# A change to a kernel

A Trainium2 kernel in raw Bass. Each change is traced through the code before it is run; then its result is given, and at the end why.

## The inputs

From the reference program:

~~~python
D_MODEL = 1024
BATCH = 1
SEQ = 1024
DEPTH = 2
N_HEADS_A = 8
HEAD_DIM = 64
WIDTH_A = N_HEADS_A * HEAD_DIM
N_IDX_HEADS = 8
IDX_DIM = 32
TOPK_MAX = 256
Q_BLOCK = 128
IDX_SCALE = (N_IDX_HEADS ** -0.5) * (IDX_DIM ** -0.5)
N_GROUPS_B = 8
GROUP_DIM_B = 64
WIDTH_B = N_GROUPS_B * GROUP_DIM_B
CHUNK = 128
IN_SPLITS = (WIDTH_A, HEAD_DIM, HEAD_DIM, N_IDX_HEADS * IDX_DIM, IDX_DIM, N_IDX_HEADS, WIDTH_B, WIDTH_B)
IN_WIDTH = WIDTH_A + 2 * HEAD_DIM + N_IDX_HEADS * IDX_DIM + IDX_DIM + N_IDX_HEADS + 2 * WIDTH_B
CONV_WIDTH = 31
D_FF = 4 * D_MODEL
ROPE_THETA = 10000.0
EPS = 1e-6
N_EVEN = (DEPTH + 1) // 2
N_ODD = DEPTH // 2
kernel_name = "hybrid_dsa_gmlp_conformer_block"
_drawn_inputs = setup_inputs
def setup_inputs(seed: int = 0) -> dict:
    key = jax.random.key(seed)
    ks = jax.random.split(key, 24)
    f32 = jnp.float32
    nrm = lambda k, shape, scale: jax.random.normal(k, shape, f32) * scale
    gain = lambda k, shape: 1.0 + 0.05 * jax.random.normal(k, shape, f32)
    x = jax.random.normal(ks[0], (BATCH, SEQ, D_MODEL), f32)
    offs = jax.random.randint(ks[1], (BATCH, 1), 0, 1024, dtype=jnp.int32)
    positions = (offs + jnp.arange(SEQ, dtype=jnp.int32)[None, :]).astype(jnp.int32)
    return {
        "x": x,
        "positions": positions,
        "ev_g_norm": gain(ks[2], (N_EVEN, D_MODEL)),
        "ev_w_in": nrm(ks[3], (N_EVEN, D_MODEL, IN_WIDTH), D_MODEL ** -0.5),
        "ev_g_q": gain(ks[4], (N_EVEN, HEAD_DIM)),
        "ev_g_k": gain(ks[5], (N_EVEN, HEAD_DIM)),
        "ev_g_kidx": gain(ks[6], (N_EVEN, IDX_DIM)),
        "ev_g_vb": gain(ks[7], (N_EVEN, WIDTH_B)),
        "ev_w_s": nrm(ks[8], (N_EVEN, N_GROUPS_B, CHUNK, CHUNK), 0.5 * CHUNK ** -0.5),
        "ev_b_s": 1.0 + nrm(ks[9], (N_EVEN, N_GROUPS_B, CHUNK), 0.05),
        "ev_w_out": nrm(ks[10], (N_EVEN, WIDTH_A + WIDTH_B, D_MODEL), (WIDTH_A + WIDTH_B) ** -0.5),
        "od_g_norm": gain(ks[11], (N_ODD, D_MODEL)),
        "od_w_pw1": nrm(ks[12], (N_ODD, D_MODEL, 2 * D_MODEL), D_MODEL ** -0.5),
        "od_w_dw": nrm(ks[13], (N_ODD, CONV_WIDTH, D_MODEL), CONV_WIDTH ** -0.5),
        "od_b_dw": nrm(ks[14], (N_ODD, D_MODEL), 0.01),
        "od_g_conv": gain(ks[15], (N_ODD, D_MODEL)),
        "od_w_pw2": nrm(ks[16], (N_ODD, D_MODEL, D_MODEL), D_MODEL ** -0.5),
        "ff_g_norm": gain(ks[17], (DEPTH, D_MODEL)),
        "ff_w1": nrm(ks[18], (DEPTH, D_MODEL, D_FF), D_MODEL ** -0.5),
        "ff_w2": nrm(ks[19], (DEPTH, D_FF, D_MODEL), 0.5 * D_FF ** -0.5),
    }
def setup_inputs(seed=0):
    import zlib
    import numpy as np
    out = dict(_drawn_inputs(seed))
    spreads = {}
    factors = {'ev_g_q': 8.0,
     'ev_g_k': 8.0,
     'ev_g_kidx': 5.064,
     'ev_g_vb': 7.143,
     'od_b_dw': 6.855,
     'ev_b_s': 4.107,
     'od_g_norm': 3.249,
     'od_g_conv': 3.043}
    for name, (base, spread) in spreads.items():
        noise = np.random.default_rng([zlib.crc32(name.encode()), seed]).standard_normal(out[name].shape)
        drawn = base * np.exp(spread * noise) if base else spread * noise
        out[name] = __import__('jax').numpy.asarray(drawn.astype(out[name].dtype))
    for name, factor in factors.items():
        out[name] = (out[name] * factor).astype(out[name].dtype)
    return out
~~~

## The kernel

This version passes the check below. Parts that the changes do not touch are left out, as marked.

~~~python
from contextlib import ExitStack
import numpy as np
import concourse.bass as bass
from concourse import mybir
ALU = mybir.AluOpType
ACT = mybir.ActivationFunctionType
F32 = mybir.dt.float32
F32R = mybir.dt.float32r
I32 = mybir.dt.int32
AX_X = mybir.AxisListType.X
P = 128
SEQ = 1024
D = 1024
KT = D // P
HALF = 512
HT = HALF // P
HEADS, HD = 8, 64
# ... lines 18 to 20 left out
GROUPS, GD = 8, 64
IDX_SCALE = (IH ** -0.5) * (ID ** -0.5)
CONV = 31
EPS = 1e-6
# ... lines 25 to 42 left out
FIRST = {}
# ... lines 44 to 62 left out
LATE = 6
# ... lines 64 to 91 left out
    first = 32 * half if half or a <= HEADS else HEADS
# ... lines 93 to 97 left out
    first = 32 * half if half or a <= HEADS + 1 else HEADS
# ... lines 99 to 105 left out
    first = sum(n for at, n in LOGIT_PLAN.items() if at < s)
# ... lines 107 to 117 left out
        for _, _, kind, t in events(s):
            if kind in ("k", "qi"):
                groups += [(kind, t, g) for g in range(1 + (kind == "qi"))]
    for half in range(2):
# ... lines 122 to 140 left out
UPS = {("ff0", 0): 0, ("ff0", 1): 32, ("ff1", 0): 64, ("ff1", 1): 64 + 8 * SOLO}
# ... lines 142 to 178 left out
CREDIT = 2
# ... lines 180 to 216 left out
def build(nc, x_t, positions, inv_freq, weights, gains, g_head, g_vb, w_s, b_s, w_dw, out_t):
    with ExitStack() as ctx:
        base = (nc.sbuf_base + 31) // 32 * 32
        def put(name, at, shape, dt=F32):
            size = int(np.prod(shape[1:])) * 4
            return nc.alloc_sbuf_tensor_at(name, shape, dt, offset=base + at), at + size
        KB = 1024
        h_buf, _ = put("h_buf", 0, [P, 2, KT, HALF], F32R)
        hid_buf, _ = put("hid_buf", 32 * KB, [P, 2, KT, HALF], F32R)
        first_p, _ = put("first_p", 32 * KB, [P, 2, KT, HALF])
        w_buf, _ = put("w_buf", 64 * KB, [P, 2, KT, HALF], F32R)
        raw, _ = put("raw", 96 * KB, [P, 2, KT, P])
        xt0, _ = put("xt0", 104 * KB, [P, KT, HALF])
        xt1, _ = put("xt1", 120 * KB, [P, KT, HALF])
# ... lines 231 to 237 left out
        pos_i, _ = put("pos_i", at_pos, [P, 8], I32)
# ... lines 239 to 241 left out
        for half in range(2):
# ... lines 243 to 249 left out
        q_tok, _ = put("q_tok", 120 * KB, [P, 8, HEADS, HD])
        x_in, _ = put("x_in", 120 * KB, [P, KT, HALF])
# ... lines 252 to 256 left out
        assert a <= 32 * KB
        k_t, a = put("k_t", 136 * KB, [P, SEQ], F32R)
# ... lines 259 to 267 left out
        early, _ = put("early", a, [P, 2, KT, P])
        qi_t6, _ = put("qi_t6", a, [P, IH, P], F32R)
        qi_t7, _ = put("qi_t7", 120 * KB, [P, IH, P], F32R)
        late_tmp, _ = put("late_tmp", 124 * KB, [P, 2, HALF])
        b_tok, a = put("b_tok", a, [P, 8, HALF])
        y_buf, c = put("y_buf", 136 * KB, [P, KT, CONV - 1 + HALF])
        c_buf, c = put("c_buf", c, [P, KT, HALF])
        u_ring, c = put("u_ring", c, [P, 2, HALF])
        v_ring, c = put("v_ring", c, [P, 2, HALF])
        assert c <= a
        ident, a = put("ident", a, [P, P])
        ones, a = put("ones", a, [P, P])
        tri, a = put("tri", a, [P, P])
        gain, a = put("gain", a, [P, 6, KT])
        gh, at_half = put("gh", a, [P, HD + 2 * KH])
        minus_half, end_half = put("minus_half", at_half, [P, HEADS])
        wdw, a = put("wdw", a, [P, KT, CONV])
        assert end_half <= a
# ... lines 286 to 291 stand in the diff
        qi_t1, _ = put("qi_t1", at_sums, [P, IH, P], F32R)
        qi_t = [None, None, qi_t0, qi_t1, qi_t0, qi_t1, qi_t6, qi_t7]
# ... lines 294 to 298 left out
        late_rope, _ = put("late_rope", a, [P, HALF])
        gvb, a = put("gvb", a, [P, HALF])
        end_z = a
# ... lines 302 to 317 stand in the diff
        h_first, at = put("h_first", 136 * KB + KT * (CONV - 1 + HALF) * 4, [P, KT, HALF])
        b_kept, at = put("b_kept", at, [P, 4, HALF])
        w_more, at = put("w_more", at_t_ring, [P, 2, 2, 4, P])
        w_sum, _ = put("w_sum", at, [P, 2, 2, 4, P])
# ... lines 322 to 330 stand in the diff
            return (tap_early if n < sum(PW1_POOL) else u_ring)[:, n % 2]
        def gflat(g, k):
            return gain[:, g, bass.ds(k, 1)]
        psum = nc.alloc_psum_tensor("psum", [P, 8, HALF], F32)
        pos_f = small[:, 0:8]
        r_tok = small[:, 8:16]
        st_v, st_y, st_a = small[:, 16:20], small[:, 20:24], small[:, 24:28]
# ... lines 338 to 340 left out
        r_inv = small[:, 64:72]
# ... lines 342 to 350 left out
        def sem(name):
            return ctx.enter_context(nc.semaphore(name))
# ... lines 353 to 370 left out
        prep_sq = sem("prep_sq")
        prep_lo = sem("prep_lo")
# ... lines 373 to 379 stand in the diff
        z_sq = sem("z_sq")
        r_up = sem("r_up")
# ... lines 382 to 402 left out
        hid_lo = sem("hid_lo")
# ... lines 404 to 408 left out
        conv_sum = sem("conv_sum")
# ... lines 410 to 440 left out
        PREPS = ["z0", "z1", "ff0_0", "pw1_0", "ff0_1", "pw1_1", "ff1_0", "ff1_1"]
# ... lines 442 to 449 stand in the diff
        def name_of(stage, half):
# ... lines 451 to 455 left out
        def slot(buf, a, n):
# ... lines 457 to 463 left out
        def logits_of(a, n):
            if a < 32:
                return psum[:, logit_banks(a), 0:n]
            return psum[:, logit_banks(a):logit_banks(a) + 2, :].rearrange("p b n -> p (b n)")[:, 0:n]
# ... lines 468 to 523 left out
        def _(sp):
            def unit(w, block_index, slot):
                sp.wait_ge(lo_up, w - 1)
                sp.dma_start(raw[:, slot], weights[block_index]).then_inc(landed[slot], 16)
            def x_tile(half, k):
                if half and k == 0:
                    sp.wait_ge(prep_lo, KT)
# ... lines 531 to 603 left out
            for n, (m, block_index, late) in enumerate(W_LOADS):
# ... lines 605 to 607 left out
                elif n < W_SLOTS:
                    sp.wait_ge(hid_lo, CREDIT + HIDDEN)
# ... lines 610 to 625 left out
        def _(pe):
# ... lines 627 to 630 left out
            def sums_by_token(sums, bank=7):
                for j in range(HT):
# ... lines 633 to 641 stand in the diff
                    pe.wait_ge(tr_read, n - 2)
                    done = [at for at in CATS if at <= n - 3]
                    if done:
                        pe.wait_ge(cat_lo, len(done))
                for dst, src in parts(psum[:, 4 + n % 3, :]):
                    tr = nc.tensor.transpose(dst, src, ident[:])
                tr.then_inc(tr_up, 1)
            pe.wait_ge(consts_up, CONSTS)
            nc.tensor.matmul(psum[:, 6, 0:P], ones[:], tri[:], start=True, stop=True).then_inc(far_up, 1)
            def project(s):
# ... lines 652 to 667 left out
                for k in range(KT):
                    if c == KV and j == 0:
                        pe.wait_ge(prep_lo, half * KT + k + 1)
                    mm = products(acc, h_buf[:, 0, k, j * P:(j + 1) * P], h_buf[:, 1, k, j * P:(j + 1) * P],
                                  wb[:, 0, k, 0:n], wb[:, 1, k, 0:n], k == 0, k == KT - 1)
                    if k == KT - 1:
                        mm.then_inc(z_up, 1)
# ... lines 675 to 699 left out
            def spatial(t):
# ... lines 701 to 705 left out
                for g in range(GROUPS):
                    mm = nc.tensor.matmul(psum[:, 7, g * GD:(g + 1) * GD], ws[:, g, :], qz[:, g * GD:(g + 1) * GD],
                                          start=True, stop=True)
                mm.then_inc(spat_up, 1)
            def sums_of_x(half):
                pe.wait_ge(prep_sum, KT * (half + 1))
# ... lines 712 to 735 left out
            def scores(a):
# ... lines 737 to 754 left out
                for c0 in range(0, P * (t + 1), HALF):
# ... lines 756 to 758 left out
                    mm = nc.tensor.matmul(dst, turned_queries(t)[:, h, :], k_lo_t[:, c0:c1], start=False, stop=t >= 2)
                if t < 2:
                    if a == 0:
                        pe.wait_ge(tri_made, 1)
                    mm = nc.tensor.matmul(dst[:, t * P:(t + 1) * P], ident[:], tri_up[:], start=False, stop=True)
                mm.then_inc(qk_up, 1)
# ... lines 765 to 771 left out
            def values(a):
# ... lines 773 to 778 left out
                for b in range(t + 1):
                    mm = nc.tensor.matmul(psum[:, 7, h * HD:(h + 1) * HD], slot(pt_buf, a, P * (t + 1))[:, b * P:(b + 1) * P],
                                          v_tok[:, b, :], start=(b == 0), stop=(b == t))
                mm.then_inc(pv_up, 1)
            def attention_slot(a, half=0):
# ... lines 784 to 793 left out
                    turn_probs(turned_at(half, a))
                if summed_at(half, a) is not None:
# ... lines 796 to 801 stand in the diff
                for k in range(4, KT):
                    products(psum[:, slot, :], w_buf[:, 0, k, cols], w_buf[:, 1, k, cols],
                             hid_buf[:, 0, k, :], hid_buf[:, 1, k, :], k == 4, False)
            def attention(half):
# ... lines 806 to 810 left out
                        pe.wait_ge(qk_masked, end)
                        gated_half(first, 0)
# ... lines 813 to 819 stand in the diff
                for k in range(KT):
                    if ready is not None:
                        pe.wait_ge(ready, ready_at + k + 1)
                    cols = slice(slot * P, (slot + 1) * P)
                    mm = products(psum[:, slot, :], w_buf[:, 0, k, cols], w_buf[:, 1, k, cols],
                                  operand[:, 0, k, :], operand[:, 1, k, :], k == 0, k == KT - 1)
                    if k == KT - 1:
# ... lines 827 to 832 stand in the diff
                    mm = products(psum[:, slot, :], w_buf[:, 0, k, cols], w_buf[:, 1, k, cols],
                                  hid_buf[:, 0, k, :], hid_buf[:, 1, k, :], False, k == 3)
                    if k == 3:
# ... lines 836 to 844 stand in the diff
                if count > 4:
# ... lines 846 to 874 stand in the diff
                    down = first + 16 * q + 8
                    if q == 3 and (stage, half) == ("ff0", 0):
                        units(down, 4, hidden, hid_lo, CREDIT + ups + 8 * q, ((1, lambda: queries(4)),))
                        for r in range(4):
                            unit(down + 4 + r, r, hidden)
# ... lines 880 to 891 stand in the diff
                    attention(0)
                if (name, half) == ("wout", 1):
                    attention(1)
                if name == "wout":
                    pe.wait_ge(cat_lo, 8 * (half + 1))
                    for m in range(8):
                        logits = () if half else late_logits(m)
                        if m < 3:
                            attended_half(first + m, m, logits)
                        else:
                            unit(first + m, m % 4, hid_buf, logits=logits)
                elif name in ("ff0", "ff1"):
                    mlp(name, half, *OPERAND[name, half])
# ... lines 905 to 911 stand in the diff
            for g in range(PAIRED_STEPS):
                v, term, p = g // 4, term_of(g), g % 4
# ... lines 914 to 920 left out
                for j in range(4):
# ... lines 922 to 928 left out
                    mm = nc.tensor.matmul(acc, lo, h_buf[:, 0, k, :], start=False, stop=j == 3, skip_group_check=True)
                mm.then_inc(product_up, 1)
        @block.gpsimd
        def _(pool):
            pool.sem_inc(hid_lo, CREDIT)
            pool.sem_inc(y_up, CREDIT)
            pool.sem_inc(act_lo, CREDIT)
            nc.gpsimd.memset(ident[:], 0.0).then_inc(pool_chain, 1)
            nc.gpsimd.memset(tri[:], 0.0).then_inc(pool_chain, 1)
            nc.gpsimd.memset(ones[:], 1.0).then_inc(consts_up, 1)
# ... lines 939 to 945 left out
            def split_lo(w, src, dst_hi, dst_lo, done=lo_up):
                pool.wait_ge(hi_up, w + 1)
                nc.gpsimd.tensor_tensor(dst_lo, src, dst_hi.bitcast(F32), ALU.subtract).then_inc(done, 1)
            chain = [3]
            def link(ins):
                chain[0] += 1
                ins.then_inc(pool_chain, 1)
                pool.wait_ge(pool_chain, chain[0])
# ... lines 954 to 969 left out
            def index_queries(s, t):
# ... lines 971 to 979 left out
                T(qi_stack[:, :, 1, :], q, qi_stack[:, :, 0, :].bitcast(F32), ALU.subtract).then_inc(qi_done, 1)
# ... lines 981 to 990 left out
            def rms_x(half):
                pool.wait_ge(x_var, half + 1)
                T(r_tok[:, 4 * half:4 * half + 4], st_v, minus_half[:, 0:HT], ALU.pow).then_inc(stat_diag, 1)
# ... lines 994 to 1049 left out
            def units(first, count, job=None, last=False, taps=None, taps_from=0):
                def group(i):
                    for r in range(4):
                        if not (last and isinstance(i, int) and i == count // 4 - 1 and r >= 4 - AHEAD):
                            split_main(first + 4 * i + r + AHEAD, (r + AHEAD) % 4)
                        if job:
                            job(i, r)
                        if taps:
                            add_taps(taps_from + sum(taps[:4 * i + r]), taps[4 * i + r])
                if taps:
                    for i in range(count // 4):
                        group(i)
                    return
                with pool.Fori(0, count // 4 - last) as i:
                    group(i)
                if last:
                    group(count // 4 - 1)
            def mlp(stage, half, hidden):
                first, ups = FIRST[stage, half], UPS[stage, half]
# ... lines 1069 to 1128 left out
        def _(act):
            chain = [0]
            def link(ins):
                chain[0] += 1
                ins.then_inc(act_chain, 1)
                act.wait_ge(act_chain, chain[0])
# ... lines 1135 to 1344 left out
            def units(first, count, job=None, last=False, unrolled=False, taps=None, taps_from=0):
                def group(i):
                    for r in range(4):
                        if not (last and isinstance(i, int) and i == count // 4 - 1 and r >= 4 - AHEAD):
                            split_main(first + 4 * i + r + AHEAD, (r + AHEAD) % 4,
                                       15 + first // 2 + 2 * i + (r + AHEAD) // 2)
                        if job:
                            job(i, r)
                        if taps:
                            scale_taps(taps_from + sum(taps[:4 * i + r]), taps[4 * i + r])
                if first == 0 or taps or unrolled:
                    for i in range(count // 4):
                        group(i)
                    return
                with act.Fori(0, count // 4 - last) as i:
                    group(i)
                if last:
                    group(count // 4 - 1)
# ... lines 1363 to 1410 left out
            def mlp(stage, half, hidden, following):
                first, ups = FIRST[stage, half], UPS[stage, half]
                for q in chunks_of(stage):
# ... lines 1414 to 1435 left out
                    if q == chunks_of(stage)[-1]:
                        if (stage, half) == ("ff0", 0):
                            queries(4)
                        down = first + 16 * q + 8
# ... lines 1440 to 1446 left out
            for name, half, _, count in STAGES:
# ... lines 1448 to 1470 left out
                elif name == "pw1":
# ... lines 1472 to 1478 left out
                    if half:
                        act.wait_ge(hid_lo, CREDIT + 64)
                        act.wait_ge(conv_sum, CREDIT + 8)
# ... lines 1482 to 1488 left out
                else:
                    if (name, half) == ("ff0", 1):
                        act.wait_ge(y_up, CREDIT + 9)
                    if (name, half) == ("ff1", 0):
                        act.wait_ge(y_up, CREDIT + 18)
# ... lines 1494 to 1556 left out
        def _(dve):
            V = nc.vector
            chain = [0]
            def link(ins):
# ... lines 1561 to 1591 stand in the diff
                                       in1=flat(dst, 0, k).bitcast(F32), op0=ALU.mult, op1=ALU.subtract
                                       ).then_inc(prep_lo, 1)
            def add_squares(n, ring):
                dve.wait_ge(prep_sq, n + 1)
                if not isinstance(n, int) or n >= 1:
                    dve.wait_ge(prep_sum, n)
                V.tensor_tensor(sq_sum[:], sq_sum[:], sq_ring[:, ring], ALU.add).then_inc(prep_sum, 1)
            def add_x_squares(half, k):
                n = half * KT + k
                dve.wait_ge(prep_sq, n + 1)
                if n:
                    dve.wait_ge(prep_sum, n)
                acc, square = psum[:, 7, :], (tmp if half else sq_ring)[:, k % 2]
                if k == 0:
                    ins = V.tensor_copy(acc, square)
                else:
                    ins = V.tensor_tensor(sq_sum[:] if k == KT - 1 else acc, acc, square, ALU.add)
                ins.then_inc(prep_sum, 1)
            def prep(n0, k, ring, src, dst, g):
                prep_low(n0 + k, k, src, dst, g)
                add_squares(n0 + k, ring)
            def rms_x(half):
                dve.wait_ge(stat_up, STAT[f"z{half}"] + 1)
                if half:
                    dve.wait_ge(stat_diag, 1)
# ... lines 1617 to 1622 stand in the diff
            dve.wait_ge(hi_up, 2)
            V.tensor_tensor(wb[:, 1, :, cols], src, wb[:, 0, :, cols].bitcast(F32), ALU.subtract).then_inc(second_lo, 1)
# ... lines 1625 to 1637 left out
            C2 = float(np.float32(np.round((TWO_PI - C1) * 2 ** 19) / 2 ** 19))
            C3 = float(np.float32(TWO_PI - C1 - C2))
# ... lines 1640 to 1646 left out
            for a in range(2):
                ins = V.scalar_tensor_tensor(out=rope_tables[:, a], in0=turns[:, a], scalar=-C1, in1=ang,
# ... lines 1649 to 1656 left out
            def process_keys(s, t, n):
# ... lines 1658 to 1662 left out
                for m, at in enumerate((slice(0, HD // 2), slice(HD // 2, KH))):
                    ins = V.scalar_tensor_tensor(out=x[:, :, at], in0=x[:, :, at], scalar=r_k[:, t % 2, m:m + 1],
# ... lines 1665 to 1678 left out
                for stack, src, _ in stacks:
                    ins = V.tensor_copy(stack[:, 0:2], src[:, None].broadcast_to([P, 2, 2, src.shape[2]]))
                link(ins)
                for stack, src, end in stacks:
                    d = src.shape[2]
                    ins = V.tensor_tensor(stack[:, 2:end], src[:, None].broadcast_to([P, end - 2, 2, d]),
                                          stack[:, 0:end - 2].bitcast(F32), ALU.subtract)
                ins.then_inc(z_proc, 1)
# ... lines 1687 to 1698 left out
            def gate_v(t):
# ... lines 1700 to 1702 left out
                V.tensor_tensor(b_tok[:, t, :], b_tok[:, t, :], psum[:, 7, :], ALU.mult).then_inc(spat_used, 1)
            def index_scores(n):
# ... lines 1705 to 1707 left out
                sums = psum[:, 6:8, :].rearrange("p b n -> p (b n)") if t >= LATE else scores
                dst, src, w = (scores if h == IH - 1 else sums)[:, c0:c1], relu_of(n)[:, 0:c1 - c0], w_idx[t % 4][:, h:h + 1]
                if h == 0:
                    ins = V.tensor_scalar(dst, src, w, None, ALU.mult)
                else:
                    dve.wait_ge(logit_used, n if t < 4 else n - 1)
                    ins = V.scalar_tensor_tensor(out=dst, in0=src, scalar=w, in1=sums[:, c0:c1], op0=ALU.mult, op1=ALU.add)
# ... lines 1715 to 1769 left out
            def attention_slot(a, half=0):
# ... lines 1771 to 1775 left out
                logits, m = logits_of(a, n), bias_of(a)
# ... lines 1777 to 1855 left out
            def units(first, count, *jobs):
                def group(i):
                    for r in range(4):
                        for job in jobs:
                            if job:
                                job(i, r)
                with dve.Fori(0, count // 4) as i:
                    group(i)
            def add_residual(first, half):
                def job(i, r):
# ... lines 1866 to 1872 left out
                    V.tensor_tensor(x, x, psum[:, r, :], ALU.add).then_inc(unit_read, 1)
# ... lines 1874 to 1879 left out
            def convolve(half, first_step, end_step):
                for n in range(first_step, end_step):
# ... lines 1882 to 1885 left out
                    if half and k == 0:
                        dve.wait_ge(y_up, CREDIT + 9 + 2 + ct)
                    if k == 0:
                        ins = V.tensor_scalar(acc, yflat(ct, 0), wdw[:, ct, 0:1], gain[:, B_DW, ct:ct + 1],
                                              ALU.mult, ALU.add)
                    else:
                        ins = V.scalar_tensor_tensor(out=c_buf[:, ct, :] if k == CONV - 1 else acc, in0=yflat(ct, k),
                                                     scalar=wdw[:, ct, k:k + 1], in1=acc, op0=ALU.mult, op1=ALU.add)
                    ins.then_inc(conv_step, 1)
            def first_tap(ct):
                dve.wait_ge(y_up, CREDIT + 9 + 2 + ct)
                dve.wait_ge(act_in, ct + 1)
                V.tensor_scalar(c_buf[:, ct, :], yflat(ct, 0), wdw[:, ct, 0:1], gain[:, B_DW, ct:ct + 1],
                                ALU.mult, ALU.add).then_inc(conv_first, 1)
            def conv_squares(half):
                def job(i, r):
                    done = sum(SQUARED_AT[half][:4 * i + r])
                    for at in range(done, done + SQUARED_AT[half][4 * i + r]):
                        n = 8 * half + at
                        dve.wait_ge(conv_sq, n + 1)
                        dve.wait_ge(conv_sum, CREDIT + n)
                        V.tensor_tensor(c_sum[:], c_sum[:], v_ring[:, at % 2], ALU.add).then_inc(conv_sum, 1)
                def any_job(i, r):
                    n = 4 * i + r
                    dve.wait_ge(conv_sq, n + 1)
                    dve.wait_ge(conv_sum, CREDIT + n)
                    V.tensor_tensor(c_sum[:], c_sum[:], v_ring[:, r % 2], ALU.add).then_inc(conv_sum, 1)
                return job if half else any_job
            def swish_arg(half):
                def job(i, r):
                    k = 4 * i + r
                    n = 8 * half + k
                    dve.wait_ge(act_silu, CREDIT + n - 1)
                    V.scalar_tensor_tensor(out=u_ring[:, r % 2], in0=flat(c_buf, None, k), scalar=gflat(G_CONV, k),
                                           in1=conv_bc[:], op0=ALU.mult, op1=ALU.mult).then_inc(act_in, 1)
# ... lines 1921 to 1926 left out
            def low_weights(m):
                dve.wait_ge(w_hi, m + 1)
                V.tensor_tensor(w_pair(m, 1), w_source(m), w_pair(m, 0).bitcast(F32), ALU.subtract).then_inc(w_lo, 1)
            def sum_weights(m):
# ... lines 1931 to 1940 left out
                if term in (S1, S3):
                    ins = V.tensor_tensor(dst, tiles[0], tiles[1], ALU.add if term == S1 else ALU.subtract)
                elif term == S2:
                    ins = V.tensor_tensor(dst, dst, tiles[0], ALU.subtract)
                else:
                    ins = V.tensor_tensor(dst, tiles[0], dst, ALU.subtract)
                ins.then_inc(w_summed, 1)
            def normalise_inputs():
                dve.wait_ge(h_second_up, KT)
                for k in range(KT):
                    V.tensor_tensor(h_second[:, k, :], h_second[:, k, :], rms_bc[:], ALU.mult).then_inc(h_second_up, 1)
                dve.wait_ge(h_first_in, 16)
                for k in range(KT):
                    V.scalar_tensor_tensor(out=h_first[:, k, :], in0=h_first[:, k, :], scalar=gflat(G_FF1, k),
                                           in1=rms_kept[:], op0=ALU.mult, op1=ALU.mult).then_inc(h_first_up, 1)
            def mlp(stage, half, following):
                first, ups = FIRST[stage, half], UPS[stage, half]
# ... lines 1958 to 1965 stand in the diff
                    dve.wait_ge(y_up, CREDIT + 9)
                if conv:
                    dve.wait_ge(consts_in, CONSTS_IN + 16)
                    dve.wait_ge(y_up, CREDIT + 9 * (conv_half + 1))
                for q in chunks_of(stage):
                    up, down = first + 16 * q, first + 16 * q + 8
                    def relu_scaled(i, r):
                        k = 4 * i + r
                        n = ups + 8 * q + k
                        dve.wait_ge(unit_up, up + k + 1)
                        dve.wait_ge(squared, CREDIT + n - 1)
                        V.scalar_tensor_tensor(out=t_ring[:, r % 2], in0=psum[:, r, :], scalar=0.0, in1=rms_bc[:],
# ... lines 1978 to 1984 left out
                    if late and q == 0:
                        for r in range(16):
                            if r < 8:
                                relu_scaled(r // 4, r % 4)
                            else:
                                add_residual(down, half)((r - 8) // 4, r % 4)
# ... lines 1991 to 1993 left out
                    if conv and not late and q < 3:
                        for r in range(16):
# ... lines 1996 to 1998 left out
                            else:
                                add_residual(down, half)((r - 8) // 4, r % 4)
# ... lines 2001 to 2007 stand in the diff
                        squares = conv_squares(1)
                        for r in range(8):
                            relu_scaled(r // 4, r % 4)
                            done = FF1_FROM + sum(FF1_TAPS[:16 + r])
# ... lines 2012 to 2018 stand in the diff
                    if (stage, half) == ("ff1", 1) and q == 0:
# ... lines 2020 to 2027 stand in the diff
                            split_queries(4)
                            residual, rounds = add_residual(down, half), more_topk(1)
                            units(down, 4, residual, rounds)
# ... lines 2031 to 2038 left out
                        if (stage, half) == ("ff1", 1):
                            residual = add_residual(down, half)
                            units(down, 4, residual)
# ... lines 2042 to 2053 left out
            for name, half, _, count in STAGES:
# ... lines 2055 to 2073 left out
                elif name == "wout":
                    dve.wait_ge(x_full, 32)
                    clear_sum()
                    units(first, 8, add_residual(first, half), final(0, "pw1_0", G_OD, h_buf))
                elif name == "pw2":
                    clear_sum()
                    prepare = final(half, f"ff1_{half}", G_FF1, OPERAND[name, half][1])
                    if half:
                        units(first, 8, add_residual(first, half), prepare)
                        continue
                    residual = add_residual(first, half)
                    for m in range(8):
                        done = PW2_FROM + sum(PW2_TAPS[:m])
                        residual(m // 4, m % 4)
                        convolve(1, done, done + PW2_TAPS[m] // 2)
# ... lines 2089 to 2096 stand in the diff
                            dve.wait_ge(unit_up, first + 8 * part + 4 * i + r + 1)
                            dve.wait_ge(y_up, CREDIT + p + half)
                            V.tensor_tensor((t_ring, s_ring)[r % 2][:, r // 2], psum[:, r, :], rms_bc[:], ALU.mult
                                            ).then_inc(unit_read, 1)
                        return job
                    if half:
                        dve.wait_ge(hid_lo, CREDIT + 64)
# ... lines 2104 to 2112 left out
                    else:
                        units(first, 8, scale_pair(0))
# ... lines 2115 to 2118 left out
            def sum_activations(v, z):
# ... lines 2120 to 2138 left out
                V.tensor_tensor(dst, left, right, ALU.subtract).then_inc(b_sum, 1)
            def read_hidden(g):
# ... lines 2141 to 2143 left out
                V.tensor_tensor(x, product_bank(g), x, ALU.add).then_inc(product_read, 1)
            def read_output(g):
# ... lines 2146 to 2149 left out
                V.tensor_tensor(x, x, product_bank(g), ALU.add).then_inc(product_read, 1)
# ... lines 2151 to 2168 left out
def kernel(**inputs):
# ... lines 2170 to 2181 left out
    def mlp_blocks(layer):
        up = units_of(np.asarray(inputs["ff_w1"])[layer])[0].reshape(4, 8, P, KT, P)
        down = units_of(np.asarray(inputs["ff_w2"])[layer])
# ... lines 2185 to 2196 left out
    arrays = {
# ... lines 2198 to 2204 left out
        "w_s": np.asarray(inputs["ev_w_s"])[0].transpose(2, 0, 1),
        "b_s": np.asarray(inputs["ev_b_s"])[0].T,
# ... lines 2207 to 2213 stand in the diff
    build(nc, *args, out_t)
    r = run_bass_kernel_spmd(nc, [arrays], core_ids=[0])
    return np.ascontiguousarray(r.results[0]["out_t"].reshape(D, SEQ).T)[None]
~~~

## The check

Each version is built for the chip and then run in the instruction-level simulator with its race detector on. The run must end, and the outputs must be finite and agree with the reference within bounds. A version can fail by a data race, a semaphore race, a deadlock, NaN or inf, wrong values, a read of memory that it has not written, or a refusal by the build. The simulator fills memory that was never written with NaN and refuses most reads of bytes that still belong to an earlier tile. The race detector takes semaphore waits and drains, with what follows from them, as order. Queue order serves between TensorE's matmuls and transposes, except in the row-tile case below; on another engine it does not order a compute instruction's write after an earlier compute instruction's read, whatever the distance. It also counts as data races, when nothing orders them, two engines on one PSUM bank and 32-partition quadrant, reads included; two matmuls from different row tiles of one tiling mode into one bank and quadrant; and two Pool instructions in which different Q7 cores both read or both write the same 16 partitions, the cores being counted from each operand's start partition. A wait on an engine's compute instruction covers its earlier compute instructions. Most reads of SBUF or PSUM bytes last written under another tensor's name are refused, padding included.

## Change 1, to the kernel above

~~~diff
--- before.py
+++ after.py
@@ -286,6 +286,7 @@
         small, a = put("small", a, [P, 176])
         at_sums = a
         sq_ring, a = put("sq_ring", a, [P, 2, HALF])
+        sq_lo, _ = put("sq_lo", a, [P, HALF], F32R)
         sq_sum, a = put("sq_sum", a, [P, HALF])
         again = a
         qi_t0, a = put("qi_t0", again, [P, IH, P], F32R)
@@ -302,16 +303,19 @@
         a_tok0, _ = put("a_tok0", again, [P, HALF])
         rms_bc, a = put("rms_bc", again, [P, HALF])
         tri_up, _ = put("tri_up", a, [P, P])
-        diag_buf, a = put("diag_buf", a, [P, HALF])
+        root, _ = put("root", a, [P, HALF])
+        sum_hi, a = put("sum_hi", a, [P, HALF], F32R)
         at_t_ring = a
         t_ring, a = put("t_ring", a, [P, 2, HALF])
         mask2, _ = put("mask2", a, [P, 3 * P])
         s_ring, a = put("s_ring", a, [P, 2, HALF])
         conv_bc, a = put("conv_bc", a, [P, HALF])
+        c_lo, _ = put("c_lo", a, [P, HALF], F32R)
         c_sum, a = put("c_sum", a, [P, HALF])
         tap_early, _ = put("tap_early", a, [P, 2, HALF])
         a_tok, a = put("a_tok", a, [P, HALF])
-        rms_kept, _ = put("rms_kept", a, [P, HALF])
+        rms_kept, end_kept = put("rms_kept", a, [P, HALF])
+        mean_r, end_mean = put("mean_r", max(end_kept, end_z), [P, P], F32R)
         b_f32, _ = put("b_f32", 0, [P, 2, KT, HALF])
         pair_hid, _ = put("pair_hid", 32 * KB, [P, 2, KT, HALF])
         h_second, _ = put("h_second", 136 * KB, [P, KT, HALF])
@@ -322,9 +326,8 @@
         w_kept, _ = put("w_kept", at_sums, [P, 2, 2, 4, P])
         q_t1 = nc.alloc_sbuf_tensor_at("q_t1", [P, HEADS, P], F32R, offset=base + at_t_ring)
         q_t = [q_t0, q_t1]
-        assert max(a + 2 * KB, end_z) + base <= nc.sbuf_usable_end, (a, end_z)
+        assert end_mean + base <= nc.sbuf_usable_end, (a, end_z)
         x_kept = nc.dram_tensor("x_kept", (P, KT, HALF), F32)
-        diag = diag_buf[:]
         def yflat(k, at):
             return y_buf[:, k, bass.ds(at, HALF)]
         def scaled_tap(n):
@@ -373,7 +376,8 @@
         prep_sum = sem("prep_sum")
         stat_up = sem("stat_up")
         stat_diag = sem("stat_diag")
-        stat_bc = sem("stat_bc")
+        stat_split = sem("stat_split")
+        mean_up = sem("mean_up")
         z_up = sem("z_up")
         z_read = sem("z_read")
         z_proc = sem("z_proc")
@@ -442,8 +446,8 @@
         PREP = {name: n for n, name in enumerate(PREPS)}
         STATS = ["z0", "z1", "ff0_0", "pw1_0", "ff0_1", "conv0", "pw1_1", "ff1_0", "conv1", "ff1_1"]
         STAT = {name: n for n, name in enumerate(STATS)}
-        BCS = [s for s in STATS if s[0] != "z"]
-        BC = {name: n for n, name in enumerate(BCS)}
+        MEANS = [s for s in STATS if s[0] != "z"]
+        MEAN = {name: n for n, name in enumerate(MEANS)}
         OPERAND = {("ff0", 0): (h_buf, hid_buf), ("pw1", 0): (h_buf, None), ("ff0", 1): (hid_buf, h_buf),
                    ("pw1", 1): (hid_buf, None), ("pw2", 0): (h_buf, hid_buf), ("ff1", 0): (hid_buf, h_buf),
                    ("pw2", 1): (hid_buf, h_buf), ("ff1", 1): (h_buf, hid_buf)}
@@ -633,9 +637,11 @@
                     mm = nc.tensor.matmul(psum[:, bank, j:j + 1], sums[:, j * P:(j + 1) * P], ones[:, 0:1],
                                           start=True, stop=True)
                 mm.then_inc(stat_up, 1)
-            def broadcast_rms():
-                mm = nc.tensor.matmul(psum[:, 7, :], ones[:], diag, start=True, stop=True)
-                mm.then_inc(stat_bc, 1)
+            def mean_of(name, sum_lo):
+                pe.wait_ge(stat_split, MEAN[name] + 1)
+                nc.tensor.matmul(psum[:, 7, :], mean_r[:], sum_hi[:], start=True, stop=False)
+                mm = nc.tensor.matmul(psum[:, 7, :], mean_r[:], sum_lo[:], start=False, stop=True)
+                mm.then_inc(stat_up, 1)
             def transpose_group(key, parts):
                 n = TR[key]
                 if n >= 3:
@@ -796,6 +802,7 @@
                     values(summed_at(half, a))
             for s in range(NSTEP):
                 project(s)
+            pe.wait_ge(mean_up, 1)
             def gated_half(m, slot):
                 pe.wait_ge(lo_up, 32 + m + 1)
                 cols = slice(slot * P, (slot + 1) * P)
@@ -813,7 +820,7 @@
                 gated_half(first + 1, 1)
                 cat(4 * half + 3, 1)
                 gated_half(first + 2, 2)
-            def unit(m, slot, operand, ready=None, ready_at=0, logits=()):
+            def unit(m, slot, operand, ready=None, ready_at=0, logits=(), mean=None):
                 pe.wait_ge(lo_up, 32 + m + 1)
                 if not isinstance(m, int) or m >= 4:
                     pe.wait_ge(unit_read, m - 3)
@@ -827,6 +834,8 @@
                         mm.then_inc(unit_up, 1)
                     if k % 2 and logits:
                         index_logits(logits[k // 2])
+                    if k == 1 and mean:
+                        mean_of(*mean)
             def attended_half(m, slot, logits=()):
                 cols = slice(slot * P, (slot + 1) * P)
                 for k in range(4):
@@ -836,9 +845,9 @@
                         mm.then_inc(unit_up, 1)
                     if logits:
                         index_logits(logits[k])
-            def units(first, count, operand, ready=None, ready_at=0, after=()):
+            def units(first, count, operand, ready=None, ready_at=0, after=(), mean=None):
                 for r in range(4):
-                    unit(first + r, r, operand, ready if r == 0 else None, ready_at)
+                    unit(first + r, r, operand, ready if r == 0 else None, ready_at, mean=mean if r == 1 else None)
                     for at, job in after:
                         if at == r:
                             job()
@@ -846,29 +855,13 @@
                     with pe.Fori(1, count // 4) as i:
                         for r in range(4):
                             unit(first + 4 * i + r, r, operand)
-            def rms_jobs(name, prep):
-                def take():
-                    pe.wait_ge(prep_sum, KT * (PREP[prep] + 1))
-                    sums_by_token(sq_sum)
-                def spread():
-                    pe.wait_ge(stat_diag, STAT[name] + 1)
-                    broadcast_rms()
-                return ((0, take), (1, spread))
-            def conv_rms_jobs(half):
-                def take():
-                    pe.wait_ge(conv_sum, CREDIT + 8 * (half + 1))
-                    sums_by_token(c_sum)
-                def spread():
-                    pe.wait_ge(stat_diag, STAT[f"conv{half}"] + 1)
-                    broadcast_rms()
-                return ((0, take), (1, spread))
             def mlp(stage, half, operand, hidden):
                 first = FIRST[stage, half]
                 name = name_of(stage, half)
                 ups = UPS[stage, half]
                 for q in chunks_of(stage):
                     if q == 0:
-                        units(first, 8, operand, prep_lo, KT * PREP[name], rms_jobs(name, name))
+                        units(first, 8, operand, prep_lo, KT * PREP[name], mean=(name, sq_lo))
                     else:
                         units(first + 16 * q, 8, operand)
                     late = q == SOLO - 1 and (stage, half) == ("ff1", 0)
@@ -880,12 +873,12 @@
                             if r == 2:
                                 scores(32)
                         continue
-                    after = ()
+                    mean = None
                     if late:
-                        after = conv_rms_jobs(1)
+                        mean = ("conv1", c_lo)
                     elif q == 3 and (stage, half) == ("ff0", 1):
-                        after = conv_rms_jobs(0)
-                    units(down, 8, hidden, hid_lo, CREDIT + ups + 8 * q, after)
+                        mean = ("conv0", c_lo)
+                    units(down, 8, hidden, hid_lo, CREDIT + ups + 8 * q, mean=mean)
             for name, half, _, count in STAGES:
                 first = FIRST[name, half]
                 if (name, half) == ("wout", 0):
@@ -905,7 +898,7 @@
                 elif name == "pw1":
                     n = name_of(name, half)
                     operand = OPERAND[name, half][0]
-                    units(first, 8, operand, prep_lo, KT * PREP[n], rms_jobs(n, n))
+                    units(first, 8, operand, prep_lo, KT * PREP[n], mean=(n, sq_lo))
                     units(first + 8, 8, operand)
                 else:
                     units(first, 8, OPERAND[name, half][0], act_lo, CREDIT + 8 * half)
@@ -1561,31 +1554,29 @@
                 chain[0] += 1
                 ins.then_inc(dve_chain, 1)
                 dve.wait_ge(dve_chain, chain[0])
-            def rsqrt(dst, v, n):
-                y, a = st_y[:, 0:n], st_a[:, 0:n]
+            def rms_of(name, sums, sum_lo, dst):
+                if name in PREP:
+                    dve.wait_ge(prep_sum, KT * (PREP[name] + 1))
+                else:
+                    dve.wait_ge(conv_sum, CREDIT + KT * (1 + (name == "conv1")))
+                link(V.tensor_copy(sum_hi[:], sums[:]))
+                V.tensor_tensor(sum_lo[:], sums[:], sum_hi[:].bitcast(F32), ALU.subtract
+                                ).then_inc(stat_split, 1)
+                dve.wait_ge(stat_up, STAT[name] + 1)
+                v, y, a, b = psum[:, 7, :], root[:], dst[:], sums[:]
                 link(V.tensor_scalar(y.bitcast(I32), v.bitcast(I32), 1, None, ALU.logical_shift_right))
-                link(V.tensor_scalar(y.bitcast(I32), y.bitcast(I32), -1.0, float(0x5F3759DF), ALU.mult, ALU.add))
-                for step in range(3):
-                    link(V.tensor_tensor(a, y, y, ALU.mult))
-                    link(V.scalar_tensor_tensor(out=a, in0=a, scalar=-0.5, in1=v, op0=ALU.mult, op1=ALU.mult))
-                    link(V.scalar_tensor_tensor(out=dst if step == 2 else y, in0=a, scalar=1.5, in1=y,
-                                                op0=ALU.add, op1=ALU.mult))
-            def rms_of(name, dst):
-                dve.wait_ge(stat_up, STAT[name] + 1)
-                link(V.tensor_scalar(st_v[:, 0:HT], psum[:, 7, 0:HT], 1.0 / D, EPS, ALU.mult, ALU.add))
-                rsqrt(dst, st_v[:, 0:HT], HT)
-            def rms_diag(name):
-                rms_of(name, r_inv[:, 0:HT])
-                for j in range(HT):
-                    ins = V.tensor_scalar(diag[:, j * P:(j + 1) * P], ident[:], r_inv[:, j:j + 1], None, ALU.mult)
-                    if j < HT - 1:
-                        link(ins)
-                ins.then_inc(stat_diag, 1)
-            def rms_spread(name, dst):
-                dve.wait_ge(stat_bc, BC[name] + 1)
-                link(V.tensor_copy(dst[:], psum[:, 7, :]))
+                link(V.tensor_scalar(y.bitcast(I32), y.bitcast(I32), -1.0, float(0x5F1FFFF9), ALU.mult, ALU.add))
+                link(V.tensor_tensor(a, y, y, ALU.mult))
+                link(V.scalar_tensor_tensor(out=a, in0=a, scalar=-0.703952253, in1=v, op0=ALU.mult, op1=ALU.mult))
+                link(V.scalar_tensor_tensor(out=y, in0=a, scalar=0.703952253 * 2.38924456, in1=y,
+                                            op0=ALU.add, op1=ALU.mult))
+                link(V.tensor_tensor(a, y, y, ALU.mult))
+                link(V.tensor_tensor(a, a, v, ALU.mult))
+                link(V.tensor_scalar(b, a, 0.375, -1.25, ALU.mult, ALU.add))
+                link(V.tensor_tensor(b, b, a, ALU.mult))
+                link(V.scalar_tensor_tensor(out=a, in0=b, scalar=1.875, in1=y, op0=ALU.add, op1=ALU.mult))
             def clear_sum():
-                link(V.memset(sq_sum[:], 0.0))
+                link(V.memset(sq_sum[:], EPS * D / P))
             def prep_low(n, k, src, dst, g):
                 dve.wait_ge(prep_hi, n + 1)
                 V.scalar_tensor_tensor(out=flat(dst, 1, k), in0=src, scalar=gflat(g, k),
@@ -1617,6 +1608,7 @@
                 V.tensor_scalar(st_v, psum[:, 2 if half else 7, 0:HT], 1.0 / D, EPS, ALU.mult, ALU.add).then_inc(x_var, 1)
             dve.sem_inc(conv_sum, CREDIT)
             dve.wait_ge(far_up, 1)
+            V.tensor_scalar(mean_r[:], ones[:], 1.0 / D, None, ALU.mult).then_inc(mean_up, 1)
             link(V.scalar_tensor_tensor(out=far[:], in0=tri[:], scalar=1 / NEG, in1=psum[:, 6, 0:P],
                                         op0=ALU.mult, op1=ALU.mult))
             wb, cols, src = z_block(1)
@@ -1958,8 +1950,7 @@
                 name = name_of(stage, half)
                 conv = CONV_IN.get((stage, half))
                 conv_half = int(half == 0)
-                rms_diag(name)
-                rms_spread(name, rms_bc)
+                rms_of(name, sq_sum, sq_lo, rms_bc)
                 if (stage, half) == ("ff1", 0):
                     link(V.tensor_copy(rms_kept[:], rms_bc[:]))
                 if (stage, half) == ("ff0", 1):
@@ -2001,7 +1992,7 @@
                             convolve(0, CONV * KT * done // CONV_UNITS, CONV * KT * (done + 1) // CONV_UNITS)
                         continue
                     if late:
-                        link(V.memset(c_sum[:], 0.0))
+                        link(V.memset(c_sum[:], EPS * D / P))
                     if q >= 2 and (stage, half) == ("ff0", 0):
                         topk((5, 6), STEPS_01 + 4 * (q - 2 + 16 * q))
                     if late:
@@ -2012,7 +2003,7 @@
                             convolve(1, done, done + FF1_TAPS[16 + r])
                             squares(r // 4, r % 4)
                     elif conv and q == 3:
-                        link(V.memset(c_sum[:], 0.0))
+                        link(V.memset(c_sum[:], EPS * D / P))
                         units(up, 8, relu_scaled, conv_squares(0))
                     else:
                         units(up, 8, relu_scaled, more_topk(0))
@@ -2020,8 +2011,7 @@
                         normalise_inputs()
                     if q == chunks_of(stage)[-1]:
                         if conv:
-                            rms_diag(conv)
-                            rms_spread(conv, conv_bc)
+                            rms_of(conv, c_sum, c_lo, conv_bc)
                         if following:
                             clear_sum()
                         if (stage, half) == ("ff0", 0):
@@ -2089,8 +2079,7 @@
                         prepare(m // 4, m % 4)
                         convolve(1, done + PW2_TAPS[m] // 2, done + PW2_TAPS[m])
                 elif name == "pw1":
-                    rms_diag(f"pw1_{half}")
-                    rms_spread(f"pw1_{half}", rms_bc)
+                    rms_of(f"pw1_{half}", sq_sum, sq_lo, rms_bc)
                     def scale_pair(part):
                         def job(i, r):
                             p = 8 * half + 4 * part + 2 * i + r // 2
@@ -2207,7 +2196,8 @@
         "w_dw": np.asarray(inputs["od_w_dw"])[0].reshape(CONV, KT, P).transpose(2, 1, 0),
     }
     arrays = {name: np.ascontiguousarray(a) for name, a in arrays.items()}
-    nc = bacc.Bacc("TRN2", target_bir_lowering=False, num_devices=1)
+    nc = bacc.Bacc("TRN2", target_bir_lowering=False, num_devices=1,
+                   dynamic_dma_scratch_size=1024)
     args = [nc.dram_tensor(name, a.shape, mybir.dt.from_np(a.dtype), kind="ExternalInput").ap()
             for name, a in arrays.items()]
     out_t = nc.dram_tensor("out_t", (KT, P, SEQ), F32, kind="ExternalOutput").ap()
~~~

### Trace

1. The hunks, in order.
 - Layout: `sq_lo` (F32R) is put at the address of `sq_sum`, `root` at the address of `sum_hi` (the old `diag_buf` slot), and `c_lo` at the address of `c_sum`. `mean_r`, 512 B, goes at `max(end_kept, end_z)`, and the size assert is rewritten.
 - Semaphores: `stat_bc` goes, `stat_split` and `mean_up` come. `BCS` becomes `MEANS`.
 - PE: `mean_of` (two F32R matmuls into bank 7) replaces the token sums and the diagonal broadcast. It sits at k == 1 of the second unit. One wait on `mean_up` follows the projections.
 - DVE: `rms_of` works on [P, 512]; `rsqrt`, `rms_diag` and `rms_spread` go. The clears of `sq_sum` and `c_sum` become `EPS * D / P`. `mean_r` is written after `far_up`.
 - Host: `dynamic_dma_scratch_size=1024`.

2. Space. `mean_r` is 512 B past the end of both phases. Tail from `at_sums`: `sq_ring` 4096, `sq_sum` 2048, `rms_bc` 2048, `sum_hi` 2048, `t_ring` 4096, `s_ring` 4096, `conv_bc`, `c_sum`, `a_tok`, `rms_kept` 2048 each, which is 26624 B. `at_sums` depends on left-out sizes, so the total cannot be formed. The Trainium skill's SBUF page gives a 16 KiB descriptor scratch out of 224 KiB. Asking for 1 KiB instead should make room for well over 512 B. The visible DMA is issued from `sp`; whether Pool issues any is in left-out lines.

3. Does another tensor cover `mean_r`? `tap_early` starts at `a_tok` and is 4096 B, so it ends at `end_kept`. `late_rope` and `gvb` end by `end_z`. `w_more` is 8192 B from `at_t_ring`, ending with `s_ring`; `w_kept` is 8192 B from `at_sums`, ending with `rms_bc`. None reaches it.

4. `mean_r` readiness. DVE writes it from `ones` after `dve.wait_ge(far_up, 1)`, and PE raised `far_up` after `pe.wait_ge(consts_up, CONSTS)`, so `ones` is written. PE waits `mean_up` before any `mean_of`. DVE's increment needs only `far_up`, which PE raises before `project`, so there is no cycle.

5. In-place split. `link(V.tensor_copy(sum_hi[:], sums[:]))` completes first. Then `sum_lo = sums - sum_hi` reads `sq_sum` and writes the same bytes as `sq_lo`, element over element in one instruction with equal size and order. Of the split sums PE reads `sum_hi` and `sq_lo` (for the conv sums `c_lo`), under the names that wrote them. Afterwards `y = root` is written before being read, and `b = sums[:]` is written by `tensor_scalar(b, a, 0.375, -1.25...)` before `b*a`. No read crosses names here.

6. Does DVE overwrite what PE still reads? `root` and `b` are written after `dve.wait_ge(stat_up, STAT[name] + 1)`, which the second mean matmul raises, and a wait covers PE's earlier instructions. Counts: z0 and z1 give 2; ff0_0 has STAT 2 and waits 3, MEAN 0 and waits `stat_split` 1; pw1_0 waits 4 and 2; conv0 has STAT 5 and MEAN 3, waiting 6 and 4; ff1_1, the last, waits 10 and 8. One increment each.

7. Is `sq_sum`, now destroyed, cleared before its next accumulation? Visible sites are `if following: clear_sum()`, wout and pw2. `c_sum` is memset at `late` and at `conv and q == 3`, before `conv_squares`. The old code also had to clear before a new sum. The z path does not use the seed: at k == KT-1 it writes `acc + square` into `sq_sum`, and it keeps its own EPS.

8. `sum_hi` is written earlier than `diag_buf` was: after `prep_sum`, not after `stat_up`. Can PE still read those bytes, which were `tri_up` and the second half of `qi_t0`? For ff0_0 the DVE has passed the squares, each fed by a wout unit's `unit_up`. PE instructions after the last such increment are the k = 7 logits of unit 7, in wout half 0, and the first matmuls of ff0_0, which read `w_buf` and `h_buf`. The former are late logits, and `LATE = 6` points to `qi_t6` and `qi_t7`, placed at `early` and 120 KB, not at `again`. `tri_up` is read only for t < 2 in attention, earlier on PE. Queue order covers these under `unit_up`. The list in `late_logits` is left out, so that much is inferred.

9. `rms_bc` serves as scratch `a` from the third arithmetic step. Its earlier DVE readers (`relu_scaled`, pair scaling, the copy into `rms_kept`) precede the first `link`, whose self-wait covers all of them. `a_tok0` in the same bytes is read by PE before the `stat_up` increment. `conv_bc` is read by `swish_arg` on DVE, covered by the same self-wait.

10. Bank 7. PE writes it after `stat_split`, hence after all earlier DVE accesses to the bank, late index sums included. DVE reads it three times: the shift, the product with -0.703952253, and `tensor_tensor(a, a, v)`. Could PE write again before the third? In-stage, unit first+4 waits `unit_read` at first+1, raised by DVE only after the linked `rms_of` chain. Later bank 7 writers come behind that. Transposes use banks 4 to 6, and the open unit group is in bank 1, so `start=True` on bank 7 clears no bits of it: the PSUM page makes the zero region one bank.

11. Deadlock. PE in unit first+1, k = 1, waits `stat_split`. DVE needs only its own `prep_sum` (ff0_0: 24) or `conv_sum` (conv0 CREDIT+8, conv1 CREDIT+16), from squares run before `rms_of`. Those depend on earlier units, already issued. For conv0 DVE first runs `relu_scaled` for the up units, which PE has finished before the down units. The first unit's `hid_lo` needs those activations, not `rms_of(conv)`. The sequences advance.

12. Removed waits: PE's on `prep_sum` and `conv_sum` are subsumed by `stat_split`, raised later by the same DVE. `stat_diag` loses its DVE increments; the visible remaining wait is `stat_diag, 1` for z, met by Pool's `rms_x`. Left-out uses of `stat_diag` or `rsqrt` cannot be judged.

13. Values. The seed 8e-6 over 128 partitions sums to 1.024e-3; times 1/1024 that is 1e-6 = EPS. 1/D is a power of two, exact in F32R, and hi plus lo keeps the sum nearly to fp32. First step: y·(1.68191 − 0.70395·v·y²), the intended form, error near 7e-4. Second: a = v·y², y(1.875 − 1.25a + 0.375a²), third order, leaving about 1e-9 before rounding. The constant rounds to 0x5F200000 in fp32 arithmetic, harmless for a seed.

14. Legality. Each DVE step has at most one PSUM tensor input. Outputs are 4-byte and in SBUF. Both matmul operands are F32R, written by instructions with F32R outputs, N = 512, one bank.

15. Weighing. No fault is found on printed lines. The riskiest new access is the early write of `sum_hi`, closed by the `unit_up` and self-wait chain of step 8; second is the overlay of `sq_lo` on `sq_sum`, closed by the `stat_up` wait. What remains uncertain is the smaller DMA scratch and unseen users of removed names. The forecast is a pass.

Verdict before the run: it passes the check (chance of passing: 82 in 100).

### Result

The version passed the check. It also gave the right result on a Trainium2 chip.

## Why change 1 passed

A near version read memory that it had not written, or went out of bounds:

~~~text
RuntimeError: Attempt to read data for sbuf tensor mean_r_99 (id: 56) accessed memory that's potentially conflicting with
  - b_tok_94 (line 222, 
~~~

From that version to this one:

~~~diff
--- before.py
+++ after.py
@@ -276,6 +276,4 @@
         v_ring, c = put("v_ring", c, [P, 2, HALF])
         assert c <= a
-        mean_r, c = put("mean_r", c, [P, P], F32R)
-        assert c <= a
         ident, a = put("ident", a, [P, P])
         ones, a = put("ones", a, [P, P])
@@ -317,5 +315,6 @@
         tap_early, _ = put("tap_early", a, [P, 2, HALF])
         a_tok, a = put("a_tok", a, [P, HALF])
-        rms_kept, _ = put("rms_kept", a, [P, HALF])
+        rms_kept, end_kept = put("rms_kept", a, [P, HALF])
+        mean_r, end_mean = put("mean_r", max(end_kept, end_z), [P, P], F32R)
         b_f32, _ = put("b_f32", 0, [P, 2, KT, HALF])
         pair_hid, _ = put("pair_hid", 32 * KB, [P, 2, KT, HALF])
@@ -328,5 +327,5 @@
         q_t1 = nc.alloc_sbuf_tensor_at("q_t1", [P, HEADS, P], F32R, offset=base + at_t_ring)
         q_t = [q_t0, q_t1]
-        assert max(a + 2 * KB, end_z) + base <= nc.sbuf_usable_end, (a, end_z)
+        assert end_mean + base <= nc.sbuf_usable_end, (a, end_z)
         x_kept = nc.dram_tensor("x_kept", (P, KT, HALF), F32)
         def yflat(k, at):
@@ -2198,5 +2197,6 @@
     }
     arrays = {name: np.ascontiguousarray(a) for name, a in arrays.items()}
-    nc = bacc.Bacc("TRN2", target_bir_lowering=False, num_devices=1)
+    nc = bacc.Bacc("TRN2", target_bir_lowering=False, num_devices=1,
+                   dynamic_dma_scratch_size=1024)
     args = [nc.dram_tensor(name, a.shape, mybir.dt.from_np(a.dtype), kind="ExternalInput").ap()
             for name, a in arrays.items()]
~~~

The place most easily broken is the address of `mean_r`. DVE writes it once, after `dve.wait_ge(far_up, 1)`, before the token phase. PE reads it in each of the eight calls of `mean_of`, the last for `ff1_1`. Its 512 B must therefore belong to no other tensor in use between that write and the last of these reads. The line `mean_r, end_mean = put("mean_r", max(end_kept, end_z), [P, P], F32R)` puts it past both tails, and the new assert bounds `end_mean`.

The near version put it behind `v_ring`, at 136 KB + 41920 B, under `assert c <= a`. That assert only keeps it below `a`, where the 16384 B of `b_tok` end. The overlay is safe for `y_buf` and its neighbours because they are first used after the token phase, but `mean_r` is written before it. `gate_v` then writes `b_tok`. The message names exactly this pair: a read of `mean_r` conflicting with `b_tok`, most likely the first mean matmul. On a chip the bytes would hold token data (not run).

The deciding rule, that bytes last written under another name are refused, comes from the checker and the message. That the bytes overlap is taken from the message: the start of `b_tok` depends on left-out lines, and the printed code shows only that `mean_r` ended no later than `b_tok` does. The smaller `dynamic_dma_scratch_size` came with the move, likely to make room; no run shows whether it was needed. The passing version also gave the right result on the chip.

The trace in hindsight. The forecast was right. Step 3 decided it: `mean_r` stands past `end_kept` and `end_z`, which the near version lacked. Step 15 ranked the early write of `sum_hi` as riskiest and did not name the long life of `mean_r`. The recounts hold: 26624 B of tail, `stat_up` 3 to 10, `stat_split` 1 to 8, seed 8e-6 · 128 / 1024 = 1e-6.

Step 2 on scratch, step 8 on `late_logits`, step 9 on PE reading `a_tok0` and step 12 on other users of removed names rested on left-out lines. The build and run settle the names, and show that space suffices; for the orders of steps 8 and 9 the race detector found no fault.

To carry over. When a change adds a constant written once at the start and read until the end, check its bytes against every tensor of every phase. An assert that only keeps it inside an overlay region does not protect it from an earlier phase's tensor such as `b_tok`.
